# A change to a kernel

A Trainium2 kernel in Tile. Each change is traced through the code before it is run; then its result is given, and at the end why.

## The inputs

From the reference program:

~~~python
D_MODEL = 1024
BATCH = 1
SEQ = 1024
DEPTH = 1
POOL_WINDOWS = (2, 4, 8, 16)
POOL_GROUPS = len(POOL_WINDOWS)
POOL_WIDTH = D_MODEL // 2
POOL_GROUP_DIM = POOL_WIDTH // POOL_GROUPS
HEAD_DIM = 64
N_Q_HEADS = D_MODEL // 128
N_KV_HEADS = 2
Q_PER_KV = N_Q_HEADS // N_KV_HEADS
ATTN_WIDTH = N_Q_HEADS * HEAD_DIM
KV_WIDTH = N_KV_HEADS * HEAD_DIM
WINDOW = 128
BLOCK = WINDOW
ROPE_THETA = 10000.0
N_BRANCHES = 2
IN_COLS = POOL_WIDTH + ATTN_WIDTH + 2 * KV_WIDTH + N_BRANCHES * D_MODEL
SPLITS = (POOL_WIDTH, POOL_WIDTH + ATTN_WIDTH, POOL_WIDTH + ATTN_WIDTH + KV_WIDTH,
          POOL_WIDTH + ATTN_WIDTH + 2 * KV_WIDTH)
N_GROUPS = 4
EXPERTS_PER_GROUP = 8
N_EXPERTS = N_GROUPS * EXPERTS_PER_GROUP
TOP_K = 2
D_EXPERT = D_MODEL // 2
MOE_BLOCK = 128
ALPHA = (2 * DEPTH) ** 0.25
BETA = (8 * DEPTH) ** -0.25
LN_EPS = 1e-5
kernel_name = "hybrid_pool_bandattn_hiermoe_encoder"
_drawn_inputs = setup_inputs
def setup_inputs(seed: int = 0) -> dict:
    key = jax.random.key(seed)
    ks = jax.random.split(key, 24)
    n = jax.random.normal
    f32 = jnp.float32
    C = POOL_GROUP_DIM
    return {
        "x": n(ks[0], (BATCH, SEQ, D_MODEL), f32),
        "w_in": n(ks[1], (DEPTH, D_MODEL, IN_COLS), f32) * D_MODEL ** -0.5,
        "b_in": 0.02 * n(ks[2], (DEPTH, IN_COLS), f32),
        "w_pool_mix": n(ks[3], (DEPTH, POOL_GROUPS, C, C), f32) * C ** -0.5,
        "b_pool_mix": 0.02 * n(ks[4], (DEPTH, POOL_GROUPS, C), f32),
        "pool_scale": 1.0 + 0.1 * n(ks[5], (DEPTH, POOL_WIDTH), f32),
        "attn_sink": 0.5 * n(ks[6], (DEPTH, N_Q_HEADS), f32),
        "w_pool_br": n(ks[7], (DEPTH, POOL_WIDTH, D_MODEL), f32) * POOL_WIDTH ** -0.5,
        "w_attn_br": n(ks[8], (DEPTH, ATTN_WIDTH, D_MODEL), f32) * ATTN_WIDTH ** -0.5,
        "w_o": n(ks[9], (DEPTH, D_MODEL, D_MODEL), f32) * D_MODEL ** -0.5 * BETA,
        "ln1_g": 1.0 + 0.02 * n(ks[10], (DEPTH, D_MODEL), f32),
        "ln1_b": 0.02 * n(ks[11], (DEPTH, D_MODEL), f32),
        "w_router_group": n(ks[12], (DEPTH, D_MODEL, N_GROUPS), f32) * D_MODEL ** -0.5,
        "b_router_group": 0.01 * n(ks[13], (DEPTH, N_GROUPS), f32),
        "w_router_expert": n(ks[14], (DEPTH, D_MODEL, N_EXPERTS), f32) * D_MODEL ** -0.5,
        "b_router_expert": 0.01 * n(ks[15], (DEPTH, N_EXPERTS), f32),
        "w_gate": n(ks[16], (DEPTH, N_EXPERTS, D_MODEL, D_EXPERT), f32) * D_MODEL ** -0.5,
        "w_up": n(ks[17], (DEPTH, N_EXPERTS, D_MODEL, D_EXPERT), f32) * D_MODEL ** -0.5,
        "w_down": n(ks[18], (DEPTH, N_EXPERTS, D_EXPERT, D_MODEL), f32) * D_EXPERT ** -0.5 * BETA,
        "ln2_g": 1.0 + 0.02 * n(ks[19], (DEPTH, D_MODEL), f32),
        "ln2_b": 0.02 * n(ks[20], (DEPTH, D_MODEL), f32),
    }
def setup_inputs(seed=0):
    import zlib
    import numpy as np
    out = dict(_drawn_inputs(seed))
    spreads = {}
    factors = {'b_in': 5.678,
     'b_pool_mix': 5.576,
     'attn_sink': 29.696,
     'b_router_group': 28.661,
     'b_router_expert': 23.646,
     'ln2_g': 8.05,
     'ln2_b': 8.368}
    for name, (base, spread) in spreads.items():
        noise = np.random.default_rng([zlib.crc32(name.encode()), seed]).standard_normal(out[name].shape)
        drawn = base * np.exp(spread * noise) if base else spread * noise
        out[name] = __import__('jax').numpy.asarray(drawn.astype(out[name].dtype))
    for name, factor in factors.items():
        out[name] = (out[name] * factor).astype(out[name].dtype)
    return out
~~~

## The kernel

This version passes the check below. Parts that the changes do not touch are left out, as marked.

~~~python
import math
from contextlib import ExitStack
import numpy as np
import concourse.bass as bass
import concourse.tile as tile
from concourse import mybir
from concourse.bass import ds
from concourse._compat import with_exitstack
F32 = mybir.dt.float32
F32R = mybir.dt.float32r
BF = mybir.dt.bfloat16
I32 = mybir.dt.int32
AF = mybir.ActivationFunctionType
ALU = mybir.AluOpType
AX = mybir.AxisListType
PSUM = bass.MemoryType.PSUM
DRAM = bass.MemoryType.DRAM
S = 1024
D = 1024
NT = S // 128
KT = D // 128
HD = 64
NH = 8
NKV = 2
NG = 4
EPG = 8
NE = 32
DE = 512
ALPHA = 2.0 ** 0.25
EPS = 1e-5
OVF_MAX = 32
FIXED = 4
NV = NE - FIXED
CAPS = [128] * 7 + [96] * 9 + [64] * 12
RANKS = S + 128
NBIG = 20
def f(ap):
    return ap.bitcast(F32)
# ... lines 39 to 45 left out
):
# ... lines 47 to 56 left out
    const = ctx.enter_context(tc.tile_pool(name="const", bufs=1))
    big = ctx.enter_context(tc.tile_pool(name="big", bufs=NBIG))
    dram = ctx.enter_context(tc.tile_pool(name="dram", bufs=1, space=DRAM))
    ctx.enter_context(tc.manual_schedule())
    def bigtile(shape, dt, name):
        return big.tile(shape, dt, name=name, tag="b")
    def bcast(ap, n, parts=128):
        return bass.AP(tensor=ap.tensor, offset=ap.offset, ap=[[0, parts], [1, n]])
    x1d = dram.tile([S + 128, D], F32, name="x1d")
    accd = dram.tile([S + 128, D], F32, name="accd")
    tabd = dram.tile([RANKS * NE, 2], I32, name="tabd")
    ident = const.tile([128, 128], F32, name="ident")
    identb = const.tile([128, 128], BF, name="identb")
    maskb = const.tile([128, 2, 128], BF, name="maskb")
    sinkb = const.tile([128, NH], F32, name="sinkb")
    nsinkb = const.tile([128, NH], F32, name="nsinkb")
    def split(hi, lo, src):
        act.activation(hi, src, AF.Copy)
        dve.tensor_sub(lo, src, f(hi))
    def split_new(name, raw):
        hi, lo = [bigtile(list(raw.shape), F32R, name + a) for a in "hl"]
        split(hi, lo, raw)
        return hi, lo
    def mm3(ps, lhs, rhs, first, last):
        (lh, ll), (rh, rl) = lhs, rhs
        pe.matmul(ps, lh, rh, start=first, stop=False)
        pe.matmul(ps, lh, rl, start=False, stop=False)
        pe.matmul(ps, ll, rh, start=False, stop=last)
    HALF = [slice(0, 512), slice(512, 1024)]
    xh = [bigtile([128, 2, S], F32R, f"xh{j}") for j in range(4)]
    xl = [bigtile([128, 2, S], F32R, f"xl{j}") for j in range(4)]
    def xpair(k, sl):
        return xh[k // 2][:, k % 2, sl], xl[k // 2][:, k % 2, sl]
    pa = ExitStack()
    attc = pa.enter_context(tc.tile_pool(name="attc", bufs=1, reuse_waits="tile"))
    attp = pa.enter_context(tc.tile_pool(name="attw", bufs=1, reuse_waits="tile"))
    pap = pa.enter_context(tc.tile_pool(name="pap", bufs=1, space=PSUM, reuse_waits="tile"))
    xs = [bigtile([128, 2, D], F32, f"x{j}") for j in range(4)]
    def load_x(i):
        sp.dma_start(xs[i // 2][:, i % 2, :], x[i * 128:(i + 1) * 128])
# ... lines 97 to 103 left out
    bq = attc.tile([128, 768], F32, name="bq")
    sp.dma_start(bq, bcast(b_in[512:1280], 768))
    rope = attc.tile([128, NT, 2, HD], F32, name="rope")
# ... lines 107 to 109 left out
    maskf = attp.tile([128, 2, 128], F32, name="maskf", tag="pl", bufs=3)
    sp.dma_start(maskf, c_mask)
    sp.dma_start(sinkb, bcast(attn_sink, NH))
    bch = const.tile([128, 20], F32, name="bch")
# ... lines 114 to 120 left out
    def transpose_x(i):
        for kk in range(2):
            tag, bufs = (("s", 2), (f"pT{i % 2}", 1))[kk]
            ps = pap.tile([128, 4, 128], F32, name="xT", tag=tag, bufs=bufs)
            for c in range(4):
                k = 4 * kk + c
                pe.transpose(ps[:, c, :], xs[i // 2][:, i % 2, k * 128:(k + 1) * 128], ident)
            for c in range(2):
                j = 2 * kk + c
                split(xh[j][:, :, i * 128:(i + 1) * 128], xl[j][:, :, i * 128:(i + 1) * 128],
                      ps[:, 2 * c:2 * c + 2, :])
    def rope_apply(t, i, n, tmp):
        tv = t.rearrange("p (h a d) -> p h a d", h=n, a=2)
        sv = tmp.rearrange("p (h a d) -> p h a d", h=n, a=2)
        th = t.rearrange("p (h d) -> p h d", h=n)
        for a in range(2):
            pool.tensor_mul(sv[:, :, a, :], tv[:, :, 1 - a, :],
                            rope[:, i, 1, a * 32:(a + 1) * 32][:, None, :].to_broadcast([128, n, 32]))
        pool.tensor_mul(th, th, rope[:, i, 0, :][:, None, :].to_broadcast([128, n, HD]))
        pool.tensor_add(t, t, tmp)
    KV, KD = {}, {}
    def kv_proj(i):
        ps = pap.tile([128, 256], F32, name="kvp", tag="mt"[i % 2])
        for k in range(KT):
            mm3(ps, xpair(k, slice(i * 128, (i + 1) * 128)), (wkvh[:, k, :], wkvl[:, k, :]),
                k == 0, k == KT - 1)
        kv = attp.tile([128, 256], F32, name="kv", bufs=2)
        dve.tensor_add(kv, ps, bq[:, 512:768])
        tmp = attp.tile([128, 128], F32, name="ktmp", tag="tmpa")
        rope_apply(kv[:, 0:128], i, NKV, tmp)
        KV[i] = kv
    def kv_split(i):
        kv = KV[i]
        for h in range(NKV):
            split(vS[0][:, i, h, h * 64:(h + 1) * 64], vS[1][:, i, h, h * 64:(h + 1) * 64],
                  kv[:, 128 + h * 64:128 + (h + 1) * 64])
        kd = attp.tile([128, 2, NKV, 2, HD], F32R, name="kd", tag="ph", bufs=3)
        krv = kv[:, 0:128].rearrange("p (h d) -> p h d", h=NKV)
        for r in range(2):
            act.activation(kd[:, 0, :, r, :], krv, AF.Copy)
        for r in range(2):
            dve.tensor_sub(kd[:, 1, :, r, :], krv, f(kd[:, 0, :, r, :]))
        KD[i] = kd
    def k_transpose(i):
        ps = pap.tile([128, 2, NKV, 128], F32, name="kTp", tag="o")
        for a in range(2):
            for h in range(NKV):
                pe.transpose(ps[:, a, h, :], f(KD[i][:, a, h].rearrange("p r d -> p (r d)")), ident)
        for a in range(2):
            act.activation(kT[a][:, :, i * 128:(i + 1) * 128], ps[:, a], AF.Copy)
# ... lines 171 to 179 left out
    QS, QH, QP = {}, {}, {}
    def q_proj(i, k):
        if k == 0:
            QP[i] = pap.tile([128, 512], F32, name="qp", tag="m")
        mm3(QP[i], xpair(k, slice(i * 128, (i + 1) * 128)),
            (wqh[k // 4][:, k % 4, :], wql[k // 4][:, k % 4, :]), k == 0, k == KT - 1)
        if k == KT - 1:
            q = attp.tile([128, 512], F32, name="q")
            dve.tensor_add(q, QP[i], bq[:, 0:512])
            tmp = attp.tile([128, 512], F32, name="qtmp", tag="tmpa")
            rope_apply(q, i, NH, tmp)
            QP[i] = q
    def q_split(i):
        qh = attp.tile([128, NH, 2, HD], F32R, name="qh")
        split(qh[:, :, 0, :], qh[:, :, 1, :], QP[i].rearrange("p (h d) -> p h d", h=NH))
        QH[i] = qh
    def q_transpose(i, hh):
        if hh == 0:
            QS[i] = attp.tile([128, NH, 128], F32R, name="qs", bufs=2)
        ps = pap.tile([128, 4, 128], F32, name="qTp", tag="t")
        for c in range(4):
            h = 4 * hh + c
            pe.transpose(ps[:, c, :], f(QH[i][:, h].rearrange("p r d -> p (r d)")), ident)
        act.activation(QS[i][:, 4 * hh:4 * hh + 4, :], ps, AF.Copy)
    SC, PR, ST, PT, OP, RS = {}, {}, {}, {}, {}, {}
    def krange(b):
        return max(b - 1, 0), min(b + 1, NT - 1)
    def score(n):
# ... lines 208 to 211 left out
        ps = pap.tile([128, 384], F32, name="sc", tag="s", bufs=2)
# ... lines 213 to 219 left out
        if h == 0:
            ST[b] = attp.tile([128, 4, NH], F32, name="st", bufs=3)
        st = ST[b]
# ... lines 223 to 226 left out
    def exps(n):
        b, h = divmod(n, NH)
        k0, k1 = krange(b)
        nk = k1 - k0 + 1
        ps, st = SC[n], ST[b]
        p = attp.tile([128, 384], F32, name="p", bufs=2)
        act.activation(p[:, :nk * 128], ps[:, :nk * 128], AF.Exp, bias=st[:, 1, h:h + 1],
                       scale=HD ** -0.5, accum_out=st[:, 2, h:h + 1])
        PR[n] = p
    def p_transpose(n):
        b, h = divmod(n, NH)
        g = h % 4
        k0, k1 = krange(b)
        for kt in range(k1 - k0 + 1):
            if g == 0:
                PT[kt] = pap.tile([128, 4, 128], F32, name="pT", tag=f"pT{kt}")
            pe.transpose(PT[kt][:, g, :], PR[n][:, kt * 128:(kt + 1) * 128], ident)
    PS = {}
    def pv_evac(b, kv):
        k0, k1 = krange(b)
        for kt in range(k1 - k0 + 1):
            ph = attp.tile([128, 4, 128], F32R, name="ph", bufs=3)
            pl = attp.tile([128, 4, 128], F32R, name="pl", bufs=3)
            split(ph, pl, PT[kt])
            PS[b, kv, kt] = ph, pl
    def pv(b, kv, kt):
        k0, k1 = krange(b)
        if kt > k1 - k0:
            return
        if kv == 0 and kt == 0:
            OP[b] = pap.tile([128, 512], F32, name="op", tag="o")
        ph, pl = PS[b, kv, kt]
        mm3(OP[b], (vS[0][:, k0 + kt, kv, :], vS[1][:, k0 + kt, kv, :]),
            (ph.rearrange("p g q -> p (g q)"), pl.rearrange("p g q -> p (g q)")),
            kv == 0 and kt == 0, kv == 1 and kt == k1 - k0)
    def norm_a(b):
        st = ST[b]
        dve.tensor_add(st[:, 3, :], sinkb, st[:, 1, :])
        act.activation(st[:, 3, :], st[:, 3, :], AF.Exp)
    def norm_b(b):
        st = ST[b]
        dve.tensor_add(st[:, 3, :], st[:, 3, :], st[:, 2, :])
        dve.reciprocal(st[:, 3, :], st[:, 3, :])
        rx = attp.tile([128, 4, 2, HD], F32, name="rx", tag="kv", bufs=2)
        act.activation(rx, st[:, 3, :].rearrange("p (k g) -> p g k", k=2)[:, :, :, None].to_broadcast(
            [128, 4, 2, HD]), AF.Copy)
        RS[b] = rx
    def r_transpose(b):
        rp = pap.tile([128, 4, 128], F32, name="rp", tag="t")
        for g in range(4):
            pe.transpose(rp[:, g, :], RS[b][:, g].rearrange("p k d -> p (k d)"), ident)
        rs = attp.tile([128, 512], F32, name="rs", tag="kv", bufs=2)
        act.activation(rs, rp.rearrange("p g q -> p (g q)"), AF.Copy)
        RS[b] = rs
    def o_evac(b):
        o = attp.tile([128, 4, 128], F32, name="o", tag="tmpa")
        dve.tensor_mul(o.rearrange("p g q -> p (g q)"), OP[b], RS[b])
        for j in range(2):
            split(oh[j][:, :, b * 128:(b + 1) * 128], ol[j][:, :, b * 128:(b + 1) * 128],
                  o[:, 2 * j:2 * j + 2, :])
    wqh, wql = [None, None], [None, None]
    def wq_split(h, part):
        if part == 0:
            wqh[h], wql[h] = [bigtile([128, 4, 512], F32R, f"wq{a}{h}") for a in "hl"]
        sl = slice(2 * part, 2 * part + 2)
        split(wqh[h][:, sl], wql[h][:, sl], wq[h][:, sl])
# ... lines 293 to 317 left out
    LA = 2
# ... lines 319 to 322 left out
    WH = {}
    def w_prefetch(key, c0, pool_):
        raw = pool_.tile([128, KT, 128], F32, name="wraw", tag="b" if pool_ is big else "wraw")
        sp.dma_start(raw, w_in[:, c0:c0 + 128].rearrange("(k p) c -> p k c", p=128))
        WH[key] = raw
    def hl_split(key, hl=None):
        if hl is None:
            hl = bigtile([128, 2, KT, 128], F32R, "ghl")
        split(hl[:, 0], hl[:, 1], WH[key])
        WH[key] = hl
    graw, GF = [None], [None]
    def gate_fill(half, k):
        if k == 0:
            GF[0] = pap.tile([128, 512], F32, name="gf", tag="m")
        hl = WH["g", 0]
        mm3(GF[0], (hl[:, 0, k, :], hl[:, 1, k, :]), xpair(k, HALF[half]), k == 0, k == KT - 1)
        if k == KT - 1:
            act.activation(graw[0][:, half, :], GF[0], AF.Identity, bias=bch[:, 12:13])
    N = NT * NH
    for n in range(N + 4):
# ... lines 343 to 372 left out
        if h == 0 and b:
            norm_a(b - 1)
        if h == 1 and b:
            norm_b(b - 1)
        if h == 2 and 0 < b < NT - 1:
            q_split(b + 1)
        if h in (3, 4) and b + 1 < NT:
            q_transpose(b + 1, h - 3)
        if h == 2 and b:
            r_transpose(b - 1)
    pa.close()
    pb = ExitStack()
    gp = pb.enter_context(tc.tile_pool(name="gp", bufs=1, reuse_waits="tile"))
    gpp = pb.enter_context(tc.tile_pool(name="gpp", bufs=2, space=PSUM, reuse_waits="tile"))
    pmb = gp.tile([128, 2, 4], F32, name="pmb")
    sp.dma_start(pmb[:, 0], b_pool_mix.rearrange("g p -> p g"))
    sp.dma_start(pmb[:, 1], pool_scale.rearrange("(g p) -> p g", p=128))
    cnt = gp.tile([128, 4, 16], F32, name="cnt")
    sp.dma_start(cnt, bass.AP(tensor=c_cnt.tensor, offset=c_cnt.offset, ap=[[0, 128], [1, 64]]))
    mg = {}
    def br_prefetch(s):
# ... lines 394 to 396 left out
        raw = gp.tile([128, 4, 128], F32, name="braw")
        if kind == "a":
            for h in range(NKV):
                sp.dma_start(raw[h * 64:(h + 1) * 64],
                             w_attn_br[h * 256:(h + 1) * 256, j * 128:(j + 1) * 128].rearrange(
                                 "(g p) c -> p g c", p=64))
        else:
            sp.dma_start(raw, w_pool_br[:, j * 128:(j + 1) * 128].rearrange("(g p) c -> p g c", p=128))
        WH["b", s] = raw
    def br_split(s):
        hl_split(("b", s), gp.tile([128, 2, 4, 128], F32R, name="bhl", bufs=2))
    def channels(key, half):
        ps = gpp.tile([128, 512], F32, name="gps", bufs=3)
        hl = WH[key]
        for k in range(KT):
            mm3(ps, (hl[:, 0, k, :], hl[:, 1, k, :]), xpair(k, HALF[half]), k == 0, k == KT - 1)
        return ps
    def branch(key, act_hi, act_lo, half):
        ps = gpp.tile([128, 512], F32, name="yps", bufs=3)
        hl = WH[key]
        for g in range(4):
            mm3(ps, (hl[:, 0, g, :], hl[:, 1, g, :]),
                (act_hi[g // 2][:, g % 2, HALF[half]], act_lo[g // 2][:, g % 2, HALF[half]]),
                g == 0, g == 3)
        return ps
    UORD = (3, 2, 1, 0)
    steps = [("a", j) for j in range(8)] + [("u", j) for j in UORD] + [("p", j) for j in range(8)]
    def prefetch(s):
        kind, j = steps[s]
        w_prefetch(("g", s), {"a": 1280 + 1024, "p": 1280, "u": 0}[kind] + j * 128, gp)
    P = {}
    def pool_setup():
        raw = gp.tile([128, 4, 128], F32, name="mraw", tag="braw")
        sp.dma_start(raw, w_pool_mix.rearrange("g c d -> c g d"))
        WH["mix"] = raw
        hl_split("mix", gp.tile([128, 2, 4, 128], F32R, name="mhl"))
        P["h"] = [bigtile([128, 2, S], F32R, f"ph{j}") for j in range(2)]
        P["l"] = [bigtile([128, 2, S], F32R, f"pl{j}") for j in range(2)]
    W2 = S + 16
    def pool_window(j):
# ... lines 437 to 440 left out
        for s in range(j + 1):
            dst = gp.tile([128, W2], F32, name="wsum", bufs=2)
            a, b_ = (1, 0) if s == 0 else (d // 2, d // 2)
            lo, hi = lo + a, hi - b_
            dve.tensor_add(dst[:, lo:hi], src[:, lo - a:hi - a], src[:, lo + b_:hi + b_])
            src = dst
            d *= 2
        pooled = gp.tile([128, S], F32, name="pooled")
        dve.scalar_tensor_tensor(pooled, src[:, 8:8 + S], 1.0 / w, u[:, 8:8 + S],
                                 op0=ALU.mult, op1=ALU.subtract)
        e = gp.tile([128, 16], F32, name="edge")
        for sl, c0, n in ((0, 0, w // 2), (8, S - w // 2 + 1, w // 2 - 1)):
            if n <= 0:
                continue
            dve.tensor_mul(e[:, sl:sl + n], src[:, 8 + c0:8 + c0 + n], cnt[:, j, sl:sl + n])
            dve.tensor_sub(pooled[:, c0:c0 + n], e[:, sl:sl + n], u[:, 8 + c0:8 + c0 + n])
# ... lines 457 to 459 left out
    def pool_mix(j):
        hl, mix = P["pooled", j], WH["mix"]
        m = gp.tile([128, S], F32, name="pooled")
        for half in range(2):
            ps = gpp.tile([128, 512], F32, name="yps", bufs=3)
            mm3(ps, (mix[:, 0, j, :], mix[:, 1, j, :]), (hl[:, 0, HALF[half]], hl[:, 1, HALF[half]]),
                True, True)
            dve.tensor_scalar(m[:, HALF[half]], ps, pmb[:, 0, j:j + 1], pmb[:, 1, j:j + 1],
                              op0=ALU.add, op1=ALU.mult)
        split(P["h"][j // 2][:, j % 2], P["l"][j // 2][:, j % 2], m)
    SG = {}
    def project(s):
        kind, j = steps[s]
        last = s + 1 == len(steps)
        if kind == "u":
            dst = gp.tile([128, W2], F32, name="u")
            P["u", j] = dst
            pool.memset(dst[:, 0:8], 0.0)
            pool.memset(dst[:, 8 + S:], 0.0)
            dst, fn, bcol = dst[:, 8:8 + S], AF.Identity, j
        else:
            dst = gp.tile([128, S], F32, name="sig", bufs=2)
            fn, bcol = AF.Sigmoid, 4 + (8 if kind == "a" else 0) + j
            SG[s] = dst
        for half in range(2):
            if s == 0:
                act.activation(dst[:, HALF[half]], graw[0][:, half, :], fn)
                continue
            ps = channels(("g", s), half)
            act.activation(dst[:, HALF[half]], ps, fn, bias=bch[:, bcol:bcol + 1])
            if half == 0:
                if not last:
                    hl_split(("g", s + 1))
                if kind != "u":
                    br_split(s)
    def combine(s):
# ... lines 496 to 503 left out
        for half in range(2):
            yps = branch(("b", s), oh if kind == "a" else P["h"], ol if kind == "a" else P["l"], half)
            if kind == "p":
                dve.tensor_mul(sig[:, HALF[half]], yps, sig[:, HALF[half]])
            for q in range(2):
                m = mg[2 * half + q][:, j, :]
                sq = sig[:, half * 512 + q * 256:half * 512 + (q + 1) * 256]
                if kind == "a":
                    dve.tensor_mul(m, yps[:, q * 256:(q + 1) * 256], sq)
                else:
                    dve.tensor_add(m, m, sq)
    wo, woh, wol = [], [], []
    def load_wo(j):
        wo.append(bigtile([128, 2, D], F32, f"wo{j}"))
        sp.dma_start(wo[j], w_o[j * 256:(j + 1) * 256].rearrange("(k p) c -> p k c", p=128))
    tri = const.tile([128, 2, 128], BF, name="tri")
    pay = const.tile([128, NT, 2, 2], I32, name="pay")
    ovc = const.tile([128, 8, NE], F32, name="ovc")
    ordc = const.tile([128, 3 * NV], F32, name="ordc")
    crow = const.tile([128, 1], F32, name="crow")
    ahot = const.tile([128, NT, NE], BF, name="ahot")
    def routing_setup():
        trif = bigtile([128, 2, 128], F32, "trif")
        sp.dma_start(trif, c_tri)
        pool.tensor_copy(tri, trif)
        sp.dma_start(pay, c_pay)
        sp.dma_start(ovc.rearrange("p j e -> p (j e)"), bcast(c_ovf, 8 * NE))
# ... lines 531 to 535 left out
        zt = bigtile([128, D], F32, "zt")
        pool.memset(zt, 0.0)
        sp.dma_start(x1d[S:S + 128], zt)
        sp.dma_start(accd[S:S + 128], zt)
    br_prefetch(0)
    br_split(0)
    for s in range(len(steps)):
        if 0 < s < len(steps) - 1:
            prefetch(s + 1)
        if s:
# ... lines 546 to 548 left out
        if s == 8:
            pool_setup()
        if s == len(steps) - 2:
            load_wo(0)
            load_wo(1)
# ... lines 554 to 560 left out
    def split_wo(j):
        hi, lo = split_new(f"wo{j}", wo[j])
        woh.append(hi)
        wol.append(lo)
    split_wo(0)
    split_wo(1)
    MS = {}
    def m_split(i, k0=0, k1=KT):
        if i not in MS:
            MS[i] = bigtile([128, 2, KT, 128], F32R, "mhl")
        hl = MS[i]
        src = mg[i // 2][:, k0:k1, (i % 2) * 128:(i % 2) * 128 + 128]
        act.activation(hl[:, 0, k0:k1], src, AF.Copy)
        (dve if i == 0 else pool).tensor_sub(hl[:, 1, k0:k1], src, f(hl[:, 0, k0:k1]))
    m_split(0, 0, 7)
    combine(len(steps) - 1)
    m_split(0, 7, 8)
    split_wo(2)
# ... lines 579 to 581 left out
    rp_ = pc.enter_context(tc.tile_pool(name="rp", bufs=1, reuse_waits="tile"))
    rpp = pc.enter_context(tc.tile_pool(name="rpp", bufs=2, space=PSUM, reuse_waits="tile"))
    ln_gb = rp_.tile([128, 2, D], F32, name="ln_gb")
    ln_g, ln_b = ln_gb[:, 0], ln_gb[:, 1]
    wr = rp_.tile([128, KT, 36], F32, name="wr")
    sp.dma_start(wr[:, :, 0:4], w_rg.rearrange("(k p) c -> p k c", p=128))
    sp.dma_start(wr[:, :, 4:36], w_re.rearrange("(k p) c -> p k c", p=128))
    br = rp_.tile([128, 36], F32, name="br")
    sp.dma_start(br[:, 0:4], bcast(b_rg, 4))
    sp.dma_start(br[:, 4:36], bcast(b_re, 32))
    rc = rp_.tile([128, 48], F32, name="rc")
# ... lines 593 to 596 left out
    def rstd_of(r, v, t):
        ti = t.bitcast(I32)
        dve.tensor_scalar(ti, v.bitcast(I32), 1, None, op0=ALU.logical_shift_right)
        dve.tensor_scalar(r.bitcast(I32), ti, -1.0, float(0x5F3759DF), op0=ALU.mult, op1=ALU.add)
        for _ in range(3):
            dve.scalar_tensor_tensor(t, r, v, r, op0=ALU.mult, op1=ALU.mult)
            dve.tensor_scalar(t, t, -0.5, 1.5, op0=ALU.mult, op1=ALU.add)
            dve.tensor_mul(r, r, t)
    XR, Z, X1 = {}, {}, {}
    def load_xr(i):
        XR[i] = rp_.tile([128, D], F32, name="xr", bufs=2)
        sp.dma_start(XR[i], x[i * 128:(i + 1) * 128])
    def out_proj(i, k0, k1):
        hl = MS[i]
        if k0 == 0:
            Z[i] = [rpp.tile([128, 512], F32, name="z", bufs=4) for _ in range(2)]
        for k in range(k0, k1):
            for half in range(2):
                mm3(Z[i][half], (hl[:, 0, k, :], hl[:, 1, k, :]),
                    (woh[k // 2][:, k % 2, HALF[half]], wol[k // 2][:, k % 2, HALF[half]]),
                    k == 0, k == KT - 1)
    def norm1(i):
        xr = XR[i]
        r = rp_.tile([128, D], F32, name="r")
        st = rp_.tile([128, 2, 6], F32, name="bnst", bufs=2)
        for half in range(2):
            dve.scalar_tensor_tensor(r[:, HALF[half]], xr[:, HALF[half]], ALPHA, Z[i][half],
                                     op0=ALU.mult, op1=ALU.add)
            dve.bn_stats(st[:, half, :], r[:, HALF[half]])
        mv = rp_.tile([128, 8], F32, name="mv", bufs=2)
        dve.bn_aggr(mv[:, 0:2], st)
        dve.tensor_scalar(mv[:, 1:2], mv[:, 1:2], EPS, None, op0=ALU.add)
        rstd_of(mv[:, 2:3], mv[:, 1:2], mv[:, 3:4])
        x1 = rp_.tile([128, D], F32, name="x1", bufs=2)
        if i == NT - 1:
            for half in range(2):
                sl = HALF[half]
                dve.tensor_scalar(x1[:, sl], r[:, sl], mv[:, 0:1], mv[:, 2:3], op0=ALU.subtract,
                                  op1=ALU.mult)
                dve.tensor_mul(x1[:, sl], x1[:, sl], ln_g[:, sl])
                dve.tensor_add(x1[:, sl], x1[:, sl], ln_b[:, sl])
        else:
            dve.scalar_tensor_tensor(mv[:, 4:5], mv[:, 0:1], -1.0, mv[:, 2:3], op0=ALU.mult, op1=ALU.mult)
            act.activation(x1, r, AF.Identity, scale=mv[:, 2:3], bias=mv[:, 4:5])
            dve.tensor_mul(x1, x1, ln_g)
            dve.tensor_add(x1, x1, ln_b)
        X1[i] = x1
    def store1(i):
        x1 = X1[i]
        sp.dma_start(x1d[i * 128:(i + 1) * 128], x1)
        acc = rp_.tile([128, D], F32, name="acc", bufs=1)
        act.activation(acc, x1, AF.Copy, scale=ALPHA)
        sp.dma_start(accd[i * 128:(i + 1) * 128], acc)
    lg = rp_.tile([128, NT, 36], F32, name="lg")
    XT1, LP = {}, {}
    def x1_transpose(i):
        XT1[i] = rp_.tile([128, KT, 128], F32, name="x1T")
        for kk in range(2):
            ps = rpp.tile([128, 4, 128], F32, name="x1Tp", bufs=2)
            for c in range(4):
                k = 4 * kk + c
                pe.transpose(ps[:, c, :], X1[i][:, k * 128:(k + 1) * 128], ident)
            act.activation(XT1[i][:, 4 * kk:4 * kk + 4, :], ps, AF.Copy)
    def logits(i):
        LP[i] = rpp.tile([128, 36], F32, name="lp", bufs=1)
        for k in range(KT):
            pe.matmul(LP[i], XT1[i][:, k, :], wr[:, k, :], start=(k == 0), stop=(k == KT - 1))
    def logits_add(i):
        dve.tensor_add(lg[:, i, :], LP[i], br)
    RT = {}
    def bc(ap, shape):
        return ap.to_broadcast(shape)
    def route_a(t0, n):
        G = lg[:, t0:t0 + n, 0:4]
        E = lg[:, t0:t0 + n, 4:36].rearrange("p t (g e) -> p t g e", g=NG)
        w = rp_.tile([128, 12, 2], F32, name="rw", bufs=1)
        o = rp_.tile([128, 8, 2, 8], F32, name="ro", bufs=1)
# ... lines 674 to 677 left out
        def col(t, s):
            return t[:, :, None].to_broadcast(s)
        def row(t, s):
            return t[:, None, :].to_broadcast(s)
        def first(d, rev, scr, m, hot, s):
            dve.scalar_tensor_tensor(scr, d, 0.0, row(rev, s), op0=ALU.is_ge, op1=ALU.mult)
            dve.tensor_reduce(m, scr, axis=AX.X, op=ALU.max)
            dve.tensor_tensor(hot, scr, col(m, s), op=ALU.is_equal)
        d4, c4, hg = o4
        d8, c8, sel, h1, h2 = o8
        dve.tensor_reduce(v[0], G, axis=AX.X, op=ALU.max)
        dve.tensor_sub(d4, G, col(v[0], s4))
        first(d4, rev4, c4, v[1], hg, s4)
        act.activation(d4, d4, AF.Exp)
        em = rp_.tile([128, 2, NG, EPG], F32, name="em", tag="em1")[:, 0:n]
        dve.tensor_mul(em, E, hg[:, :, :, None].to_broadcast([128, n, NG, EPG]))
        dve.tensor_reduce(sel, em.rearrange("p t g e -> p t e g"), axis=AX.X, op=ALU.add)
        dve.tensor_reduce(v[2], d4, axis=AX.X, op=ALU.add)
        dve.tensor_reduce(v[3], sel, axis=AX.X, op=ALU.max)
        dve.tensor_sub(d8, sel, col(v[3], s8))
        first(d8, rev8, c8, v[4], h1, s8)
        dve.scalar_tensor_tensor(sel, h1, -3.0e38, sel, op0=ALU.mult, op1=ALU.add)
        dve.tensor_reduce(v[5], sel, axis=AX.X, op=ALU.max)
        dve.tensor_sub(d8, sel, col(v[5], s8))
        dve.tensor_sub(v[6], v[5], v[3])
        act.activation(v[7], v[6], AF.Exp)
        first(d8, rev8, c8, v[8], h2, s8)
        a = rp_.tile([128, 2, 2, NG, EPG], F32, name="ah", bufs=1)[:, :, 0:n]
# ... lines 706 to 709 left out
        dve.tensor_add(ahot[:, t0:t0 + n, :], av[:, 0], av[:, 1])
        dve.scalar_tensor_tensor(v[9], v[7], 1.0, v[2], op0=ALU.add, op1=ALU.mult)
        dve.reciprocal(v[9], v[9])
        dve.tensor_copy(pay[:, t0:t0 + n, 0, 1].bitcast(F32), v[9])
        dve.tensor_mul(pay[:, t0:t0 + n, 1, 1].bitcast(F32), v[7], v[9])
        RT[t0] = av
    def rank(t0, n):
        rk = rpp.tile([128, 2, NE], F32, name="rk", bufs=1)
        for q in range(n):
            i = t0 + q
            for t in range(i):
                pe.matmul(rk[:, q, :], tri[:, 1, :], ahot[:, t, :], start=(t == 0), stop=False)
            pe.matmul(rk[:, q, :], tri[:, 0, :], ahot[:, i, :], start=(i == 0), stop=True)
        RT[t0] = rk, RT[t0]
    def route_b(t0, n):
        rk, av = RT[t0]
        m = rp_.tile([128, 2, NE], F32, name="rm", tag="em1")[:, 0:n]
        dve.tensor_add(m, rk, eio[:, None, :].to_broadcast([128, n, NE]))
        idf = rp_.tile([128, 2, 2], F32, name="idf")
        for c in range(2):
            dve.tensor_mul(av[:, c], av[:, c], m)
            dve.tensor_reduce(idf[:, c, 0:n], av[:, c], axis=AX.X, op=ALU.add)
        idx = rp_.tile([128, 2, 2], I32, name="idx", bufs=2)
        dve.tensor_copy(idx[:, :, 0:n], idf[:, :, 0:n])
        for q in range(n):
            for c in range(2):
                pool.memset(spacer, 0.0)
                st = pool.indirect_dma_start(
                    out=tabd, out_offset=bass.IndirectOffsetOnAxis(ap=idx[:, c, q:q + 1], axis=0),
                    in_=pay[:, t0 + q, c, :], in_offset=None)
                for prev in SCAT:
                    tc.declare_no_dep(st.ins, prev.ins, reason="each row has one writer")
                SCAT.append(st)
    SCAT = []
    spacer = rp_.tile([1, 1], F32, name="spacer")
    RANK = {FIXED + q: r for q, r in enumerate(list(range(1, 7)) + [0] + list(range(7, NV)))}
    TWICE = next(p for p in RANK if RANK[p] == 0)
    ROWS = {p: CAPS[RANK[p]] if p in RANK else 128 for p in range(NE)}
    ROWS["v"] = ROWS["o"] = 128
    EXP = {p: p for p in range(FIXED)}
    BLOCKS = []
    for p in range(NE):
        BLOCKS.append((p, p))
        if p == TWICE:
            BLOCKS.append(("v", p))
    SEQ, prev = [], None
    for b, p in BLOCKS:
        SEQ += [(b, p, c) for c in range(4)] + ([prev + (4,), prev + (5,)] if prev else [])
        prev = b, p
    SEQ += [prev + (4,), prev + (5,)]
    LOADS = []
    for b, p, c in SEQ:
        if (p, c) not in LOADS:
            LOADS.append((p, c))
    W = {}
    def load_chunk(key, e):
        b, c = key
        t = bigtile([128, 2, D] if c > 3 else [128, 4, DE], F32, "we")
        if c < 4:
            src = (w_gate, w_up)[c // 2][e].rearrange("(k p) c -> p k c", p=128)[:, 4 * (c % 2):4 * (c % 2) + 4, :]
        else:
            src = w_down[e].rearrange("(k p) c -> p k c", p=128)[:, 2 * (c - 4):2 * (c - 4) + 2, :]
        sp.dma_start(t, src)
        W[key] = t
    loaded = [0]
    def load_to(n):
        while loaded[0] < min(n, len(LOADS)):
            key = LOADS[loaded[0]]
            expert(key[0])
            load_chunk(key, EXP[key[0]])
            loaded[0] += 1
    def expert(p):
        if p not in EXP:
            EXP[p] = nc.values_load(perm[0:1, RANK[p]:RANK[p] + 1], engines=[mybir.EngineType.SP], min_val=FIXED,
                                    max_val=NE - 1)
    load_xr(0)
    for i in range(NT):
        if i + 1 < NT:
            load_xr(i + 1)
            m_split(i + 1)
        load_to({0: 6, 2: 7, 4: 8, 6: 9}.get(i, 0))
        if i in (4, 6):
            route_a(i - 4, 2)
        out_proj(i, 0, 2)
        if i > 1:
            logits(i - 2)
            logits_add(i - 2)
        out_proj(i, 2, KT)
        if i in (4, 6):
            rank(i - 4, 2)
        if i:
            store1(i - 1)
            x1_transpose(i - 1)
        norm1(i)
        if i in (4, 6):
            route_b(i - 4, 2)
    load_to(15)
    logits(NT - 2)
    logits_add(NT - 2)
    x1_transpose(NT - 1)
    logits(NT - 1)
    logits_add(NT - 1)
    store1(NT - 1)
    for t0, n in ((4, 2), (6, 2)):
        route_a(t0, n)
        rank(t0, n)
        route_b(t0, n)
    tabv = tabd.rearrange("(r e) c -> r e c", e=NE)
    slots = const.tile([128, FIXED, 2], I32, name="slots")
    sp.dma_start(slots, tabv[0:128, 0:FIXED, :])
    cn = rpp.tile([128, NE], F32, name="cn", tag="lp", bufs=1)
    for t in range(NT):
        pe.matmul(cn, tri[:, 1, :], ahot[:, t, :], start=(t == 0), stop=(t == NT - 1))
    cnf = const.tile([128, NE], F32, name="cnf")
# ... lines 824 to 826 left out
    mp = pd.enter_context(tc.tile_pool(name="mp", bufs=2, reuse_waits="tile"))
    mpp = pd.enter_context(tc.tile_pool(name="mpp", bufs=1, space=PSUM, reuse_waits="tile"))
    perm = const.tile([128, NV], I32, name="perm")
    novi = const.tile([128, 1], I32, name="novi")
    def order():
        sq = [128, NV, NV]
        key = mp.tile([128, NV], F32, name="key", bufs=1)
        dve.tensor_add(key, cnf[:, FIXED:], ordc[:, 0:NV])
        m = mp.tile(sq, F32, name="osq", tag="y")
        dve.tensor_tensor(m, key[:, None, :].to_broadcast(sq), key[:, :, None].to_broadcast(sq), op=ALU.is_gt)
        rk = mp.tile([128, NV], F32, name="rk", bufs=1)
        dve.tensor_reduce(rk, m, axis=AX.X, op=ALU.add)
        dve.tensor_tensor(m, rk[:, None, :].to_broadcast(sq), ordc[:, 2 * NV:, None].to_broadcast(sq),
                          op=ALU.is_equal)
        dve.tensor_mul(m, m, ordc[:, None, NV:2 * NV].to_broadcast(sq))
        dve.tensor_reduce(key, m, axis=AX.X, op=ALU.add)
        dve.tensor_copy(perm, key)
        OV["rk"] = rk
    OV = {}
    def overflow_setup():
        rk = OV["rk"]
        cap = mp.tile([128, NE], F32, name="cap", bufs=1)
        t = mp.tile([128, NV], F32, name="capt", bufs=1)
        pool.memset(cap[:, :FIXED], float(NE * ROWS[0]))
        pool.memset(cap[:, FIXED:], float(NE * CAPS[-1]))
        steps_ = [(q, CAPS[q - 1] - CAPS[q]) for q in range(1, NV) if CAPS[q - 1] != CAPS[q]] + [(1, ROWS["v"])]
        for q, d in steps_:
            dve.tensor_scalar(t, rk, float(q), float(NE * d), op0=ALU.is_lt, op1=ALU.mult)
            dve.tensor_add(cap[:, FIXED:], cap[:, FIXED:], t)
        ct = mp.tile([128, NE], F32, name="ct", bufs=1)
        dve.tensor_add(ct, cnf, ovc[:, 0, :])
        sh = [128, 8, NE]
        dve.tensor_add(ovc, ovc, cap[:, None, :].to_broadcast(sh))
        val = mp.tile(sh, F32, name="val", bufs=1)
        dve.tensor_tensor(val, ovc, ct[:, None, :].to_broadcast(sh), op=ALU.is_lt)
        pos = mp.tile([128, 8 * NE], F32, name="pos", bufs=1)
        vflat = val.rearrange("p j e -> p (j e)")
        dve.tensor_tensor_scan(pos, vflat, vflat, 0.0, op0=ALU.add, op1=ALU.bypass)
        dve.tensor_copy(novi, pos[:, 8 * NE - 1:])
        dve.tensor_mul(pos, pos, vflat)
        ctr = mp.tile([128, 1], F32, name="ctr", bufs=1)
        pool.memset(ctr, 1.0)
        OV.update(pos=pos, val=vflat, ctr=ctr)
    def overflow_next():
        v = mp.tile([128, 1], F32, name="ov", bufs=1)
        e = mp.tile([128, 1], I32, name="oe", bufs=1)
        ix = mp.tile([128, 1], I32, name="oix", bufs=1)
        dve.scalar_tensor_tensor(OV["val"], OV["pos"], OV["ctr"], ovc.rearrange("p j e -> p (j e)"),
                                 op0=ALU.is_equal, op1=ALU.mult, accum_out=v)
        dve.tensor_scalar(OV["ctr"], OV["ctr"], 1.0, None, op0=ALU.add)
        dve.tensor_copy(e, v)
        dve.tensor_scalar(e, e, NE - 1, None, op0=ALU.bitwise_and)
        dve.tensor_scalar(v, v, crow, None, op0=ALU.add)
        dve.tensor_copy(ix, v)
        return e, ix
    GA = 3
    XIN, XT, H, HT, IDX, WS = {}, {}, {}, {}, {}, {}
    def place(b, p):
        if p < FIXED:
            IDX[b] = slots[:, p, :]
            return
        expert(p)
        r0, n = (128 if b == "v" else 0), ROWS[b]
        IDX[b] = mp.tile([128, 2], I32, name="psl", bufs=8)
        sp.dma_start(IDX[b][:n], tabv[r0:r0 + n, ds(EXP[p], 1), :].rearrange("r o c -> r (o c)"))
    def gather(b):
        n = ROWS[b]
        XIN[b] = mp.tile([128, D], F32, name="xin", bufs=GA)
        pool.indirect_dma_start(out=XIN[b][:n], out_offset=None, in_=x1d,
                                in_offset=bass.IndirectOffsetOnAxis(ap=IDX[b][:n, 0:1], axis=0))
    def x_transpose(b):
        n = ROWS[b]
        XT[b] = mp.tile([128, 2, KT, 128], F32R, name="xinT", bufs=1)
        for kk in range(2):
            ps = mpp.tile([128, 4, 128], F32, name="xtp", bufs=2)
            for c in range(4):
                k = 4 * kk + c
                pe.transpose(ps[:, c, :n], XIN[b][:n, k * 128:(k + 1) * 128], ident[:n, :n])
            split(XT[b][:, 0, 4 * kk:4 * kk + 4, :n], XT[b][:, 1, 4 * kk:4 * kk + 4, :n], ps[:, :, :n])
    def w_split(key):
        WS[key] = split_new("we", W[key])
    GU, YP, YS = {}, {}, {}
    def chunk(b, p, c):
        wh, wl = WS[p, c]
        n = ROWS[b]
        if c < 4:
            t = c // 2
            if c % 2 == 0:
                GU[b, t] = mpp.tile([128, DE], F32, name=("gate", "up")[t])
            for k in range(4):
                kk = 4 * (c % 2) + k
                mm3(GU[b, t][:n], (XT[b][:, 0, kk, :n], XT[b][:, 1, kk, :n]), (wh[:, k, :], wl[:, k, :]),
                    kk == 0, kk == KT - 1)
        else:
            if c == 4:
                YP[b] = [mpp.tile([128, 512], F32, name="yp", bufs=2) for _ in range(2)]
            for k in range(2):
                kk = 2 * (c - 4) + k
                for half in range(2):
                    mm3(YP[b][half][:n], (HT[b][:, 0, kk, :n], HT[b][:, 1, kk, :n]),
                        (wh[:, k, HALF[half]], wl[:, k, HALF[half]]), kk == 0, kk == 3)
    def hidden(b):
        n = ROWS[b]
        sg = mp.tile([128, DE], F32, name="sg", bufs=1)
        act.activation(sg[:n], GU[b, 0][:n], AF.Silu)
        H[b] = mp.tile([128, DE], F32, name="h", bufs=1)
        dve.tensor_mul(H[b][:n], GU[b, 1][:n], sg[:n])
    def h_transpose(b):
        n = ROWS[b]
        ps = mpp.tile([128, 4, 128], F32, name="htp")
        for c in range(4):
            pe.transpose(ps[:, c, :n], H[b][:n, c * 128:(c + 1) * 128], ident[:n, :n])
        HT[b] = mp.tile([128, 2, 4, 128], F32R, name="hT")
        split(HT[b][:, 0, :, :n], HT[b][:, 1, :, :n], ps[:, :, :n])
    def finish(b):
        n = ROWS[b]
        y = mp.tile([128, D], F32, name="y")
        for half in range(2):
            act.activation(y[:n, HALF[half]], YP[b][half][:n], AF.Copy, scale=IDX[b][:n, 1:2].bitcast(F32))
        pool.indirect_dma_start(out=accd, out_offset=bass.IndirectOffsetOnAxis(ap=IDX[b][:n, 0:1], axis=0),
                                in_=y[:n], in_offset=None, compute_op=ALU.add)
    DEPTH, AHEAD, PLACE = 14, 3, 6
    for q in range(2):
        place(*BLOCKS[q])
        gather(BLOCKS[q][0])
    for q in range(AHEAD):
        w_split(LOADS[q])
    x_transpose(0)
    order()
    NB = len(BLOCKS)
    ORD = {b: q for q, (b, p) in enumerate(BLOCKS)}
    for q in range(2, PLACE):
        place(*BLOCKS[q])
    for q in range(2, GA):
        gather(BLOCKS[q][0])
    done = 0
    for b, p, c in SEQ:
        q = LOADS.index((p, c))
        if q == done:
            if q + AHEAD < len(LOADS):
                w_split(LOADS[q + AHEAD])
            done += 1
            load_to(q + DEPTH)
        chunk(b, p, c)
        o = ORD[b]
        nxt = [t[0] for t in BLOCKS[o + 1:o + 1 + GA]] + [None] * GA
        if c == 3:
            hidden(b)
            if nxt[0] is not None:
                x_transpose(nxt[0])
            if o == 0:
                h_transpose(b)
            if o + PLACE < NB:
                place(*BLOCKS[o + PLACE])
            if nxt[GA - 1] is not None:
                gather(nxt[GA - 1])
            if o == 1:
                overflow_setup()
        if c == 5:
            finish(b)
            if nxt[0] is not None:
                h_transpose(nxt[0])
    ln_gb2 = bigtile([128, 2, D], F32, "ln_gb2")
    ln_g2, ln_b2 = ln_gb2[:, 0], ln_gb2[:, 1]
    sp.dma_start(ln_g2, bcast(ln2_g, D))
    sp.dma_start(ln_b2, bcast(ln2_b, D))
    epst = const.tile([128, 1], F32, name="epst")
    pool.memset(epst, EPS)
    nov = nc.values_load(novi[0:1, 0:1], min_val=0, max_val=OVF_MAX)
    with tc.For_i(0, nov, 1):
        e, ix = overflow_next()
        ev = nc.values_load(e[0:1, 0:1], engines=[mybir.EngineType.SP], min_val=0, max_val=NE - 1)
        for c in range(6):
            load_chunk(("o", c), ev)
        IDX["o"] = mp.tile([128, 2], I32, name="psl", bufs=8)
        pool.indirect_dma_start(out=IDX["o"], out_offset=None, in_=tabd,
                                in_offset=bass.IndirectOffsetOnAxis(ap=ix, axis=0))
        gather("o")
        x_transpose("o")
        for c in range(4):
            w_split(("o", c))
            chunk("o", "o", c)
        hidden("o")
        h_transpose("o")
        for c in (4, 5):
            w_split(("o", c))
            chunk("o", "o", c)
        finish("o")
    pd.close()
    lp2 = ctx.enter_context(tc.tile_pool(name="lp2", bufs=2, reuse_waits="tile"))
    R = {}
    for i in range(0, NT, 2):
        t = bigtile([128, 2, D], F32, "r2")
        for q in range(2):
            R[i + q] = t[:, q]
            sp.dma_start(R[i + q], accd[(i + q) * 128:(i + q + 1) * 128])
    def stats(i0):
        mv = lp2.tile([128, 2, 8], F32, name="mv2")
        st = lp2.tile([128, 2, 2, 6], F32, name="bnst2")
        for q in range(2):
            for c in range(2):
                dve.bn_stats(st[:, q, c, :], R[i0 + q][:, HALF[c]])
            dve.bn_aggr(mv[:, q, 0:2], st[:, q])
        v, r, t, u = mv[:, :, 1], mv[:, :, 2], mv[:, :, 3], mv[:, :, 4]
        act.activation(t, v, AF.Sqrt, bias=epst)
        dve.tensor_scalar(v, v, EPS, None, op0=ALU.add)
        dve.reciprocal(r, t)
        dve.tensor_mul(t, r, r)
        dve.tensor_mul(t, t, v)
        dve.tensor_scalar(t, t, -0.5, 1.5, op0=ALU.mult, op1=ALU.add)
        dve.tensor_mul(r, r, t)
        dve.scalar_tensor_tensor(u, mv[:, :, 0], -1.0, r, op0=ALU.mult, op1=ALU.mult)
        for q in range(2):
            act.activation(R[i0 + q], R[i0 + q], AF.Identity, scale=mv[:, q, 2:3], bias=mv[:, q, 4:5])
    def scale(i0):
        for q in range(2):
            i = i0 + q
            dve.tensor_mul(R[i], R[i], ln_g2)
            (dve if i == NT - 1 else pool).tensor_add(R[i], R[i], ln_b2)
            sp.dma_start(out[i * 128:(i + 1) * 128], R[i])
    for i0 in range(0, NT, 2):
        stats(i0)
        if i0:
            scale(i0 - 2)
    scale(NT - 2)
_INS = ['x', 'w_in', 'b_in', 'w_pool_mix', 'b_pool_mix', 'pool_scale', 'attn_sink', 'w_pool_br',
        'w_attn_br', 'w_o', 'ln1_g', 'ln1_b', 'w_router_group', 'b_router_group', 'w_router_expert',
        'b_router_expert', 'w_gate', 'w_up', 'w_down', 'ln2_g', 'ln2_b']
_OUTS = [((1, 1024, 1024), 'float32')]
def _constants():
    p = np.arange(128)
    f32 = np.float32
    c = {}
    c["c_ident"] = np.eye(128, dtype=f32)
    inv = (f32(10000.0) ** (-np.arange(0, HD, 2, dtype=f32) / f32(HD))).astype(f32)
    ang = np.arange(S, dtype=f32)[:, None] * inv[None, :]
    cos, sin = np.cos(ang).astype(f32), np.sin(ang).astype(f32)
    c["c_rope"] = np.stack([np.concatenate([cos, cos], 1), np.concatenate([-sin, sin], 1)], 1)
    mask = np.zeros((128, 2, 128), f32)
    mask[:, 0] = np.where(p[None, :] < p[:, None], f32(-1e30), f32(0))
# ... lines 1067 to 1098 left out
def kernel(**inputs):
# ... lines 1100 to 1107 left out
    for name, a in given.items():
        arrays[f"in_{name}_dram"] = a
        args.append(nc.dram_tensor(f"in_{name}_dram", a.shape, _mybir.dt.from_np(a.dtype), kind="ExternalInput").ap())
    for i, (shape, dtype) in enumerate(_OUTS):
        dt = _mybir.dt.from_np(np.dtype(dtype))
        args.append(nc.dram_tensor(f"out_{i}_dram", shape, dt, kind="ExternalOutput").ap())
    with _tile.TileContext(nc) as tc:
        kernel_body(tc, *args)
    r = _run(nc, [arrays], core_ids=[0])
    got = tuple(r.results[0][f"out_{i}_dram"] for i in range(len(_OUTS)))
    return got[0]
~~~

## The check

Each version is built for the chip and then run in the instruction-level simulator with its race detector on. The run must end, and the outputs must be finite and agree with the reference within bounds. A version can fail by a data race, a semaphore race, a deadlock, NaN or inf, wrong values, a read of memory that it has not written, or a refusal by the build. The simulator fills memory that was never written with NaN and refuses most reads of bytes that still belong to an earlier tile. Tile gives a tile its slot at its first write; tiles of one tag take their slots in the order in which the code first writes them, while other ready work may be reordered; a deadlock over slots is found when the kernel is built.

## Change 1, to the kernel above

~~~diff
--- before.py
+++ after.py
@@ -803,7 +803,7 @@
         norm1(i)
         if i in (4, 6):
             route_b(i - 4, 2)
-    load_to(15)
+    load_to(16+1)
     logits(NT - 2)
     logits_add(NT - 2)
     x1_transpose(NT - 1)
@@ -945,7 +945,7 @@
             act.activation(y[:n, HALF[half]], YP[b][half][:n], AF.Copy, scale=IDX[b][:n, 1:2].bitcast(F32))
         pool.indirect_dma_start(out=accd, out_offset=bass.IndirectOffsetOnAxis(ap=IDX[b][:n, 0:1], axis=0),
                                 in_=y[:n], in_offset=None, compute_op=ALU.add)
-    DEPTH, AHEAD, PLACE = 14, 3, 6
+    DEPTH, AHEAD, PLACE = 16, 3, 6
     for q in range(2):
         place(*BLOCKS[q])
         gather(BLOCKS[q][0])
~~~

### Trace

1. The diff, hunk by hunk.
- Hunk 1: `load_to(15)` becomes `load_to(16+1)`. Two more chunks of `LOADS` are loaded after the `norm1` loop. It touches pool `big` (tag "b", `NBIG = 20`), `expert`, `EXP` and the name `perm`.
- Hunk 2: `DEPTH` goes from 14 to 16, so `load_to(q + DEPTH)` runs two chunks further ahead. It touches the same tag "b" slots.

2. Order of `LOADS`. `FIXED = 4`. `RANK` maps 4..9 to 1..6 and 10 to 0, so `TWICE = 10`. `BLOCKS` starts (0,0), (1,1), (2,2), (3,3), (4,4). `SEQ` gives each block c = 0..3, followed by c = 4, 5 of the previous block.
- indices 0–3: (0,0..3)
- 4–7: (1,0..3); 8–9: (0,4), (0,5)
- 10–13: (2,0..3); 14–15: (1,4), (1,5)
- 16–19: (3,0..3); 20–21: (2,4), (2,5)
- 22–25: (4,0..3)

3. Does hunk 1 reach `perm` before it is bound? `expert(p)` reads `perm` only `if p not in EXP`, and `EXP` holds 0..3. `load_to(17)` loads up to index 16, which is (3,0). The first key with p = 4 is index 22. In the main loop it is loaded at q = 7 (7 + 16 = 23), after `order()` has run `dve.tensor_copy(perm, key)`. Name and bytes both exist by then.

4. Slots of tag "b" at `load_to(17)`. Each raw chunk is [128,4,512] or [128,2,1024] F32, 8 KiB per partition, one slot. By this point `xs`, `xh`/`xl`, `wq`, `oh`/`ol`, `P["h"]`/`P["l"]` and `mg` have had their last printed reader traced earlier, as have `woh`/`wol` and `MS` (`out_proj(7, 2, KT)`). New loads wait only for readers that come earlier in the code. The 17 raw chunks are read only by `w_split`, later, so 17 of 20 slots are held. The load itself fits, with 3 free. Lines 824 to 826 are left out; the printed lines show no other "b" tile here.

5. The prologue `for q in range(AHEAD): w_split(LOADS[q])`. `split_new` takes two "b" tiles, hi and lo. ACT writes `hi` from raw, then DVE writes `lo` with `dve.tensor_sub(lo, src, f(hi))`. Raw is read by both, so it is freed only after lo has its slot. Hi and lo are freed only after `chunk`'s matmuls.
- Passing code, 15 raw: split 0 peaks at 17 and settles at 16; split 1 at 18 then 17; split 2 at 19 then 18.
- Changed code, 17 raw: split 0 peaks at 19 and settles at 18; split 1 peaks at 20 and settles at 19; split 2 writes hi (20), and lo needs a 21st slot.

6. What can free a slot for lo of split 2? At that moment the 20 slots are raw 2..16 (15), hi/lo of 0 and 1 (4), and hi of 2 (1). Raw 2 waits on this lo write. Raw 3 onward wait on later splits of the same tag, which are first written after it. The pair of chunk 0 is freed by `chunk(0, 0, 0)`, which reads `XT[0]`. `XT[0]` comes from `x_transpose(0)`, whose `split` has `dve.tensor_sub` traced after the blocked `dve.tensor_sub`. The body runs under `tc.manual_schedule()`. The Trainium skill, PSUM — Partial Sum Buffer, states that the VectorE queue is strict FIFO. If the traced order is kept, DVE blocks on lo of split 2, which waits on chunk 0's matmuls, which wait on the `XT[0]` lo half behind it on DVE. That is a cycle. If ready work is moved ahead, `XT` sits in pool `mp` and could run first, which would free two slots.

7. The main loop with `DEPTH = 16`, against the passing margin. At trip q the order is `w_split(q+3)`, `load_to(q+16)`, `chunk(q)`. With chunks up to q−1 finished, split q+3 sees raw q+3..q+14 (12) and pairs q..q+3 (8), total 20. With DEPTH 14 the same count is 18. So the steady state fits exactly. The first trips differ, because 17 chunks are already loaded.
- q = 0: raw 3..16 (14) plus pairs 0..3 (8) is 22, with `chunk` 0 traced after the split.
- q = 1: raw 4..16 (13) plus 8 is 21.
- q = 2: raw 5..16 (12) plus 8 is 20.
- Passing code at q = 0: raw 3..14 (12) plus 8 is 20, exactly `NBIG`.

The constant 15 was therefore the largest value that fits in traced order, which agrees with a schedule that keeps that order. At q = 0, ACT's hi write for split 3 also stands behind the blocked lo of step 6.

8. Remaining places. No engine, operand or dtype changes. Every `W[key]` is written by its DMA before `w_split` reads it. The last trips are capped by `min(n, len(LOADS))`. SBUF size is unchanged, since `bufs=NBIG` stays.

9. Weighing. Hunk 2 alone sits at 20 of 20 slots. Hunk 1 asks for 21 slots at the third prologue split and 22 at q = 0, and at the third split the freeing work, chunk 0's matmuls, needs the `XT[0]` lo half, which lies later in the traced order on DVE. A pass needs `x_transpose(0)` and chunk 0 moved ahead of the stalled split, which a manual schedule makes unlikely. The forecast is a deadlock over "b" slots, found at build.

Verdict before the run: it deadlocks (chance of passing: 14 in 100).

### Result

The version deadlocked.

~~~text
DeadlockException: Deadlock detected!
Tile wel_5486 (needed by I-5488, InstTensorTensor from kernel.py::75) is waiting for a slot of tag 'b' of pool 'big' (bufs=20); all of that tag's slots are held by we_4296, we_4298, we_4300, we_4302, we_4481, we_4697, we_4975, we_5249, we_5251, we_5253, we_5255, we_5257, we_5259, we_5261, we_5263, weh_5477, weh_5481, weh_5485, wel_5478, wel_5482.
If the tiles on a line above must be live at the same time, raise bufs= for their tag or give some of them another tag.
  line 1114, in kernel: with _tile.TileContext(nc) as tc:
~~~

## Trying a fix

Steps 5 and 6 found it: `wel_5486` is lo of split 2, facing 15 raw chunks and five halves in `bufs=20`. `XT[0]` must come first, so chunk 0 can free slots. Block "v" holds four `TWICE` pairs too long for `DEPTH` 16; loads must lag there.

~~~diff
--- before.py
+++ after.py
@@ -950,7 +950,7 @@
         place(*BLOCKS[q])
         gather(BLOCKS[q][0])
+    x_transpose(0)
     for q in range(AHEAD):
         w_split(LOADS[q])
-    x_transpose(0)
     order()
     NB = len(BLOCKS)
@@ -967,5 +967,5 @@
                 w_split(LOADS[q + AHEAD])
             done += 1
-            load_to(q + DEPTH)
+            load_to(q + DEPTH - (2 if -1 <= q - LOADS.index((TWICE, 0)) < 3 else 0))
         chunk(b, p, c)
         o = ORD[b]
~~~

With `XT[0]` written first, TensorE can run chunks 0 to 2 while splits wait: split 2 needs 17 slots once chunk 0 ends, split 3 needs 16. At `TWICE`, the lag keeps ten raw chunks beside four held pairs and one new pair, exactly 20; elsewhere 12 raw and four pairs also make 20. The risk is that TensorE may not run ahead in the build's order, but the passing kernel already needs that around block "v". Chance of passing: 83 in 100.

The patched version passed the check.

The pass confirms that 17 preloaded chunks fit once `x_transpose(0)` comes first; the patched version was not run on a chip. The patch cures the fault. It gives up two chunks of depth at q = 57 to 60. No run tested that lag alone, so its need rests on counting. The forecast's "split 2 needs 17 slots once chunk 0 ends" is false: 15 raw and two pairs make 19. Its "exactly 20" holds at q = 59; at q = 60 ten raw and six pairs make 22. Its "elsewhere 12 raw and four pairs also make 20" is false too: at q = 1 the count is 21, and the pairs of `(TWICE, 4)` and `(TWICE, 5)` are also read twice, so at q = 65 12 raw and five pairs make 22. By count, these splits wait only for chunks that TensorE can finish without work queued behind the waiting write.

## Why change 1 failed

A wait for a slot is harmless unless the reader that frees it needs, directly or through other waits, the waiting write itself, work that a kept order, here that of `tc.manual_schedule()`, holds behind the waiting write on the same engine or a tile of the same tag that is first written later. With n chunks preloaded the third split needs n + 4 slots, so the original's 19 fit in 20.

By count, `DEPTH = 16` alone holds a second cycle: at q = 59 it needs 22, and the pairs kept for block "v" await `XT["v"]`, written behind that split.

On a chip. The build stops while the instructions are being ordered, so no program exists and nothing reaches a chip.

The trace in hindsight. Steps 5 and 6 decided it. Step 6 left open whether ready work could be moved ahead; the deadlock shows that `x_transpose(0)` was not.

Step 7, "15 was therefore the largest value that fits": this is false even with the splits before `x_transpose(0)`. By count (not run), 16 preloaded chunks with `DEPTH` 14 need 20 at the third split; at q = 0 they need 21, but that split waits only for chunk 0, whose `XT[0]` is written before it. The patched version preloads 17, so its counts of 22 at q = 0 and 21 at q = 1 prove no fault alone: TensorE can finish chunks that are already split.

Step 9, "Hunk 2 alone sits at 20 of 20 slots": the pairs of `TWICE` are read twice, giving 22 at q = 59 (not run). Step 7's "the steady state fits exactly" misses the same pairs.

To carry over. When a prefetch depth rises on a tag shared by raw tiles and their hi/lo pairs, count the live tiles at each split against `bufs`, including tiles that are read twice. Where the count exceeds `bufs`, check whether the reader that frees a slot needs, directly or through other waits, the waiting write itself, work that a kept order, such as that of `tc.manual_schedule()`, holds behind the waiting write on the same engine or a tile of the same tag that is first written later.
